# A change to a kernel

A Trainium2 kernel in raw Bass. Each change is traced through the code before it is run; then its result is given, and at the end why.

## The inputs

From the reference program:

~~~python
D_MODEL = 1024
BATCH = 1
SEQ = 256
DEPTH = 2
CHUNK = 64
Q_BLOCK = 128
N_A_LAYERS = DEPTH // 2
N_B_LAYERS = DEPTH - N_A_LAYERS
RWKV_HEAD = 64
RWKV_HEADS = D_MODEL // RWKV_HEAD
DECAY_LORA = 64
ICLR_LORA = 64
GATE_LORA = 160
LNX_EPS = 64e-5
MLA_HEADS = 16
QK_NOPE = 64
QK_ROPE = 32
V_HEAD = 64
Q_LORA = 384
KV_LORA = 256
ROPE_THETA = 10000.0
NEG_INF = -1e30
D_FF = 2816
CONV_W = 3
NORM_EPS = 1e-6
ROPE_THETA_2 = 500000.0
ROPE_FRACTION = 4
N_MIXERS = 2
DIFF_HEAD_DIM = 64
DIFF_HEADS = D_MODEL // (2 * DIFF_HEAD_DIM)
DIFF_V_DIM = 2 * DIFF_HEAD_DIM
DSA_HEAD_DIM = 64
DSA_HEADS = D_MODEL // DSA_HEAD_DIM
DSA_Q_RANK = D_MODEL // 4
IDX_HEADS = 8
IDX_DIM = 64
TOPK_MAX = 256
D_FF_2 = 4 * D_MODEL
N_DIFF_LAYERS = (DEPTH + 1) // 2
N_DSA_LAYERS = DEPTH // 2
_drawn_inputs = setup_inputs
def setup_inputs(seed=0):
    out = dict(first_inputs(seed))
    for name, value in second_inputs(seed + 1).items():
        if name != "x":
            out[name + "_2"] = value
    return out
def setup_inputs(seed=0):
    import zlib
    import numpy as np
    out = dict(_drawn_inputs(seed))
    spreads = {}
    factors = {'ffn_conv_b': 4.873,
     'a_w1': 6.473,
     'a_w2': 6.807,
     'norm_mix_2': 4.338,
     'norm_mlp_2': 3.507,
     'diff_q_norm_2': 8.0,
     'diff_k_norm_2': 8.0,
     'diff_lam_q1_2': 4.913,
     'diff_lam_k1_2': 8.0,
     'diff_subln_2': 5.899,
     'dsa_cq_norm_2': 7.153,
     'dsa_q_norm_2': 8.0,
     'dsa_k_norm_2': 8.0}
    for name, (base, spread) in spreads.items():
        noise = np.random.default_rng([zlib.crc32(name.encode()), seed]).standard_normal(out[name].shape)
        drawn = base * np.exp(spread * noise) if base else spread * noise
        out[name] = __import__('jax').numpy.asarray(drawn.astype(out[name].dtype))
    for name, factor in factors.items():
        out[name] = (out[name] * factor).astype(out[name].dtype)
    return out
~~~

## The kernel

This version passes the check below. Parts that the changes do not touch are left out, as marked.

~~~python
from contextlib import ExitStack
import math
import numpy as np
import concourse.bass as bass
from concourse import mybir
F32 = mybir.dt.float32
F32R = mybir.dt.float32r
I32 = mybir.dt.int32
ALU = mybir.AluOpType
ACT = mybir.ActivationFunctionType
AX_X = mybir.AxisListType.X
P = 128
T = 256
NT = T // P
D = 1024
KT = D // P
# ... lines 17 to 50 left out
CH = 64
NCK = T // CH
# ... lines 53 to 58 left out
def program(nc, d, out_d):
# ... lines 60 to 63 left out
    with ctx:
# ... lines 65 to 74 left out
        ps = ctx.enter_context(nc.psum_tensor("ps", [P, 8, 512], F32))
# ... lines 76 to 163 left out
        xs_rdy = sem("xs_rdy")
        wk = {n: sem("wk_" + n) for n in
              ["ang", "cs",
# ... lines 167 to 197 left out
        dn = {n: sem("dn_" + n) for n in
              ["hi", "lo",
               "h2", "l2",
# ... lines 201 to 299 left out
        for w, n in [("wo0", 2), ("ffn0", 11), ("wo1", 2), ("ffn1", 11), ("din", 6), ("wo2", 2),
                     ("mlp0", 8), ("sin", 5), ("wo3", 2), ("mlp1", 8)]:
            for c in range(n):
# ... lines 303 to 311 left out
                elif c == 0:
# ... lines 313 to 337 left out
        g2a_sb, g2b_sb = lo2[:, 2048:3072], lo2[:, 3072:4096]
# ... lines 339 to 341 left out
        AR = ARf.rearrange("p (k c j t) -> p k c j t", k=KT, c=NCK, j=2)
        ARg = ARf.rearrange("p (g j t) -> p g j t", g=KT * NCK, j=2)
        sigg = c(512)
# ... lines 345 to 351 left out
        lm = dl[:, T:T + KT * NCK]
# ... lines 353 to 387 left out
        E = [zs[:, 512 * i:512 * i + 512] for i in range(2)]
# ... lines 389 to 402 left out
        def head_rows(i):
            return slice(CH * i, CH * i + CH)
# ... lines 405 to 501 left out
        STEP_ENGINE = {"nb": "v", "sk": "v", "MT": "a", "rhs": "a", "y0": "a", "h1": "v", "h2": "v",
                       "h3": "v", "S": "v", "Y": "a"}
        BANKS = {"nb": 0, "MT": 0, "sk": 1, "rhs": 2, "h1": 2, "h3": 2, "S": 2, "y0": 3, "h2": 3,
                 "Y": 3}
        ORDER = [(l, name) for name in ("nb", "sk", "MT") for l in range(2)]
        for c_ in range(NCK):
            u_, more = 2 * c_, c_ < NCK - 1
            ORDER += [(u_ + l, name) for name in ("rhs", "y0") for l in range(2)]
            for name, then in (("h1", ("nb", 0)), ("h2", ("nb", 1)), ("h3", ("sk", 0))):
# ... lines 511 to 517 left out
            ORDER += [(u_ + l, "Y") for l in range(2)]
# ... lines 519 to 535 left out
        def _(sp):
# ... lines 537 to 598 left out
            for dst, src in [(w2_sb, d["a_w2"]), (a2_sb, d["a_a2"]), (g2a_sb, d["a_g2"][0:P, :]),
                             *[(g2b_sb[32 * c:32 * c + 32, :], d["a_g2"][P:GLORA, :]) for c in range(NCK)],
# ... lines 601 to 603 left out
                             *[(rows[head_rows(i), 4 * D:],
# ... lines 605 to 612 left out
            sp.wait_ge(wk["ex"], NCK)
# ... lines 614 to 637 left out
        def _(pe):
# ... lines 639 to 641 left out
            def turn16(name):
                if name in ("o1", "o3"):
                    pe.wait_ge(pre["ov"], {"o1": 16, "o3": 40}[name])
                for t in range(NT):
                    if name in XN:
                        pe.wait_ge(xn_rdy, 2 * XN[name] + t + 1)
                    for k in range(KT):
                        o = (k % 2) * T + t * P
                        dst = ps[:, tbank(name, k // 2), o:o + P]
                        if name in LATE:
                            if k == 0:
                                pe.wait_ge(x_done, x_at(NI[name] - 1, t, 1 - t))
                            elif t and k == KT // 2:
                                pe.wait_ge(x_done, x_at(NI[name] - 1, t))
                            last = nc.tensor.transpose(dst, x[:, t, k * P:(k + 1) * P], ident)
                        elif name in NI:
                            last = mm(dst, x[:, t, k * P:(k + 1) * P], diag[:, t, :],
                                      start=True, stop=True)
                            if t == 0 and k == KT - 1:
                                if name == "n0":
                                    warm(6)
                                else:
                                    keep(2, 0)
# ... lines 665 to 668 left out
            def turn_tokens():
                rdy = 2 * XN["o0"]
                for c in range(NCK):
                    pe.wait_ge(*((wk["gx"], 1), (xn_rdy, rdy + 1), (wk["gx"], 2), (xn_rdy, rdy + 2))[c])
                    for p in range(KT):
                        o = (p % 2) * T + c * CH
                        for i in range(2):
                            r = head_rows(i)
# ... lines 677 to 679 left out
                        if c == NCK - 1 and p % 2:
# ... lines 681 to 684 left out
            def keep(n, b):
                for _ in range(n):
                    mm(ps[:, b, 0:T], ident, con[:, 0:T], start=True, stop=True)
# ... lines 688 to 708 left out
            def split_slot(a, banks, name=None, done=None, between=None, inside=None):
                n = A[a][0][2]
                for half in range(2):
                    ks = range(4 * half, 4 * half + 4)
                    pe.wait_ge(ah_rdy, 2 * SPLIT[a] + half + 1)
                    def product(t, left, right, start=False, stop=False, ready=None, ks=ks):
                        for k in ks:
                            if ready is not None and name and t == 0 and k % 2 == 0:
                                pe.wait_ge(ready, 4 * TI[name] + k // 2 + 1)
                            ins = mm(ps[:, banks[t], 0:n], left[:, k, t * P:(t + 1) * P],
                                     right[:, half, (k % 4) * n:(k % 4) * n + n],
# ... lines 720 to 763 left out
            def ffn(w, nf):
# ... lines 765 to 783 left out
                def first(ch, half, single=False):
# ... lines 785 to 833 left out
                first(0, 1)
                second(0, 0, first_one=True)
                def step(ch, par):
                    if isinstance(ch, int) and ch == 0:
                        return
                    first(ch, 0)
                    second(ch + -1, 1)
                    first(ch, 1, single=isinstance(ch, int) and ch == NCH[w] - 1)
# ... lines 842 to 855 left out
            def bonus_part(b, p, c, i):
                o, s_ = c * KT + p, CON["sel"][0] + 14 + i
                return mm(ps[head_rows(i), b, o:o + 1], fm(hflat)[:, p, c * CH:c * CH + CH],
                          con[:, s_:s_ + 1], start=True, stop=True)
            def value_job(a, j, t, with_bonus=False):
# ... lines 861 to 867 left out
                for c2 in range(2):
                    c = 2 * t + c2
                    for k in range(KT):
# ... lines 871 to 873 left out
                            for q in range(2):
                                for i in range(2):
                                    ins = bonus_part(b2, k, 2 * c2 + q, i)
                            if c2 and k == KT - 1:
                                ins.then_inc(job_rdy, 1)
                        for i in range(2):
                            last = mm(ps[head_rows(i), b, c2 * 256:c2 * 256 + 256],
                                      xi[:, k, c * CH:c * CH + CH], w[:, :, i, :],
                                      start=(k == 0), stop=(k == KT - 1))
                last.then_inc(job_rdy, 1)
            def key_sums():
                pe.wait_ge(wk["sq"], 1)
                pe.wait_ge(wk["azo"], 1)
                for k in range(KT):
                    a0 = CON["sel"][0] + 14 - 2 * k
                    for j in range(4):
                        o = k * T + j * CH
                        last = mm(ps[32 * j:32 * j + 32, 0, 0:CH], con[:, a0:a0 + 32],
                                  xnflat[:, o:o + CH], start=(k == 0), stop=(k == KT - 1))
                last.then_inc(wk["ksum"], 1)
            def key_factors():
                pe.wait_ge(wk["kinv"], 1)
                pe.wait_ge(wk["azo"], 4)
                for k in range(KT):
                    for j in range(4):
                        r = slice(32 * j, 32 * j + 32)
                        last = mm(ps[:, j, k * CH:k * CH + CH], spread[r, k * P:(k + 1) * P],
                                  kinv[r, :], start=True, stop=True)
                last.then_inc(wk["kall"], 1)
            def block_products(half):
                if half == 0:
                    pe.wait_ge(wk["kkn"], 1)
                    pe.wait_ge(wk["nab"], 1)
                for c in (2 * half, 2 * half + 1):
                    for k in range(KT):
                        for i in range(2):
                            r = head_rows(i)
                            last = mm(ps[r, c, k * CH:k * CH + CH],
                                      fm(bT)[r, k, c * CH:c * CH + CH], AR[r, k, c, 0, :],
                                      start=True, stop=True)
                last.then_inc(wk["nsn"], 1)
            def block_rows(half):
                pe.wait_ge(picks_in, 16)
                pe.wait_ge(wk["nblk"], 2)
                if half:
                    pe.wait_ge(wk["nev"], 4)
                for b, widths in enumerate(COLUMNS):
                    for w in widths:
                        i = BLK - 1 - w
                        _b, o, _w = REP[i]
                        last = mm(ps[:, b, o - 512 * b:o - 512 * b + H * w],
                                  picks[:, i * P:(i + 1) * P], nblk[half][:, :, i + 1:BLK],
                                  start=True, stop=True)
                    last.then_inc(wk["nrep"], 1)
            def token_turn(b, src, c):
                for p in range(KT):
                    for i in range(2):
                        r = head_rows(i)
                        last = mm(ps[r, b, p * CH:p * CH + CH], fm(src)[r, p, c * CH:c * CH + CH],
                                  ident[r, CH * i:CH * i + CH], start=True, stop=True)
                return last
            pe.wait_ge(early_in, 16)
            warm(6)
            turn16("n0")
            pe.wait_ge(con_in, 16)
            keep(10, 7)
            a = a_at["lora"]
            wait_a(a)
            wl = 2 * LORA + GLORA
            j = J["lora"][0]
            b = job_bank(j)
            for k in range(KT):
                for i in range(2):
                    if k % 4 == 0:
                        pe.wait_ge(xs_rdy, 2 * (k // 4) + i + 1)
                    o = k * wl + i * LORA
                    last = mm(ps[i * LORA:(i + 1) * LORA, b, 0:T], ringA[:, a % 2, o:o + LORA],
                              fm(MIXES[i][1])[:, k, :], start=(k == 0), stop=(k == KT - 1))
            last.then_inc(job_rdy, 1)
            b = job_bank(j + 1)
# ... lines 954 to 960 stand in the diff
            for k in range(KT):
                o = k * wl + 2 * LORA + P
                for c in range(NCK):
# ... lines 964 to 969 stand in the diff
                    for i, (w, v) in enumerate(((kwh[:, s % 2, :], kxh), (kwh[:, s % 2, :], kxl),
                                                (kwl[s % 2][:, :], kxh))):
                        if q == 0:
                            pe.wait_ge(*((kp["wh"], s + 1), (kp["xl"], 1), (kp["wl"], s + 1))[i])
                            if i == 0:
                                pe.wait_ge(kp["xh"], 1)
                        for k in range(KT):
                            o = k * 256 + q * P
                            last = mm(ps[:, b, q * T:(q + 1) * T], w[:, o:o + P], v[:, k, :],
                                      start=(i == 0 and k == 0), stop=(i == 2 and k == KT - 1))
                last.then_inc(job_rdy, 1)
            pe.wait_ge(const_in, 16 * 12)
            pe.wait_ge(job_out, J["lora"][0] + 1)
            for s in range(4):
                b = job_bank(J["wz"][0] + s)
                for q in range(2):
                    k = 2 * s + q
                    for i, (wsb, b2, done) in enumerate(((w2_sb, b, job_rdy), (a2_sb, s, wk["az"]))):
                        last = mm(ps[:, b2, q * T:(q + 1) * T], wsb[:, k * P:(k + 1) * P],
                                  lT[i * LORA:(i + 1) * LORA, 0:T], start=True, stop=True)
                        if q:
                            last.then_inc(done, 1)
            pe.wait_ge(xs_rdy, 10)
            for s in range(4):
                feature_job(a_at["w_r"], J["r"][0], s, fm(MIXES[4][1]))
                if s == 0:
                    key_sums()
                if s == 1:
                    key_factors()
            for half in range(2):
                block_products(half)
            pe.wait_ge(xs_rdy, 12)
            value_job(a_at["w_v"], J["v"][0], 0)
            block_rows(0)
            value_job(a_at["w_v"], J["v"][0], 1)
            value_job(a_at["w_v"] + 1, J["v2"][0], 0, with_bonus=True)
            block_rows(1)
            value_job(a_at["w_v"] + 1, J["v2"][0], 1)
            j = J["bk"][0]
            pe.wait_ge(wk["ops"], 1)
            for src in (bT, k2):
                for c in range(2):
                    token_turn(job_bank(j), src, c).then_inc(job_rdy, 1)
                    j += 1
            pe.wait_ge(wk["nev"], 8)
            for m, src in enumerate((bT, k2)):
# ... lines 1016 to 1021 stand in the diff
                b = lane_bank(u, name)
                MT, NB, AK = L["MT"][c % 2], L["NB"][c % 2], L["AK"][c % 2]
                S = Sst[c % 2]
                if name == "nb":
                    if u >= 2:
                        need(u - 2, "MT")
                    elif u == 1:
                        pe.wait_ge(job_out, J["bk"][0] + 4)
                elif name == "MT":
                    need(u, "nb")
                    pe.wait_ge(wk["ex"], c + 1)
                elif name == "rhs":
                    need(u, "sk")
                    if c:
                        need(u - 2, "S")
                    elif l == 0:
                        pe.wait_ge(wk["btc"], 2)
                elif name == "y0":
                    need(u, "rhs")
                    if c:
                        need(u - 2, "Y")
                elif name == "h1":
                    need(u, "y0")
                    need(u, "MT")
                elif name == "h2":
                    need(u, "h1")
                elif name == "h3":
                    need(u, "h2")
                elif name in ("S", "Y"):
                    need(u, "h3")
                for q in range(4):
                    p = 4 * l + q
                    fq = slice(q * CH, q * CH + CH)
                    fp = slice(p * CH, p * CH + CH)
                    j0 = slice(2 * q * CH, 2 * q * CH + CH)
                    j1 = slice(2 * q * CH + CH, 2 * q * CH + 2 * CH)
                    v = chunk(vtok, c)[:, fp]
                    toks = slice(c * CH, c * CH + CH)
                    if name == "nb":
                        for i in range(2):
                            r = head_rows(i)
                            last = mm(ps[r, b, j0], fm(bT)[r, p, toks], AR[r, p, c, 1, :],
                                      start=True, stop=True)
                        for i in range(2):
                            r = head_rows(i)
                            last = mm(ps[r, b, j1], AR[r, p, c, 0, :], fm(bT)[r, p, toks],
                                      start=True, stop=True)
                    elif name == "sk":
                        for i in range(2):
                            r = head_rows(i)
                            last = mm(ps[r, b, 2 * q * CH:2 * q * CH + 2 * CH], fm(k2)[r, p, toks],
                                      AR[r, p, c, :, :].rearrange("p j t -> p (j t)"),
                                      start=True, stop=True)
                    elif name in ("MT", "y0", "h1", "h2", "h3"):
                        left, right = {"MT": (NB[:, j1], E[c % 2][:, fp]),
                                       "y0": (E[c % 2][:, fp], L["R"][:, fq]),
                                       "h1": (MT[:, fq], L["u0"][:, fq]),
                                       "h2": (MT[:, fq], L["ua"][:, fq]),
                                       "h3": (MT[:, fq], L["ub"][:, fq])}[name]
                        for i in range(2):
                            r = head_rows(i)
                            last = mm(ps[r, b, fq], left[r], right[r], start=True, stop=True)
                    elif name == "rhs":
                        if c:
                            for i in range(2):
                                r = head_rows(i)
                                mm(ps[r, b, fq], AR[r, p, c, 0, :], S[r, fp], start=True, stop=False)
                        for i in range(2):
                            r = head_rows(i)
                            last = mm(ps[r, b, fq], AK[r, j0], v[r], start=(c == 0), stop=True)
                    elif name == "S":
                        for i in range(2):
                            r = head_rows(i)
                            mm(ps[r, b, fq], btk_at(1, c)[r, fp], v[r], start=True, stop=False)
                        for i in range(2):
                            r = head_rows(i)
                            last = mm(ps[r, b, fq], btk_at(0, c)[r, fp], L["u1"][r, fq],
                                      start=False, stop=True)
                    else:
                        if c:
                            for i in range(2):
                                r = head_rows(i)
                                mm(ps[r, b, fq], AR[r, p, c, 1, :], S[r, fp], start=True, stop=False)
                        for i in range(2):
                            r = head_rows(i)
                            mm(ps[r, b, fq], AK[r, j1], v[r], start=(c == 0), stop=False)
                        for i in range(2):
# ... lines 1109 to 1129 stand in the diff
            out_proj(0)
            keep(7, 7)
            turn16("nf0")
            ffn("ffn0", 1)
            def small_turn(b0, src, kts, n):
                pe.wait_ge(pre["tsm"], n)
                for k in range(kts):
                    for t in range(NT):
                        o = (k % 2) * T + t * P
                        last = nc.tensor.transpose(ps[:, b0 + k // 2, o:o + P],
                                                   src[:, t, k * P:(k + 1) * P], ident)
                last.then_inc(dn["turn"], 1)
            def down(i, b0, w, hi, lo, hi_rdy, lo_rdy):
                n0 = 0 if i == 0 else 4 * TI["n1"]
                wh = MW[i][0].rearrange("p (k n) -> p k n", k=KT)
                wl = MW[i][2].rearrange("p (k n) -> p k n", k=KT)
                pe.wait_ge(dn["hi"], i + 1)
                rest, low = (hi, wl, None), (lo, wh, lo_rdy)
                parts = ((hi, wh, hi_rdy), rest, low) if i == 0 else ((hi, wh, hi_rdy), low, rest)
                for part in parts:
                    left, right, rdy = part
                    if rdy is None:
                        if i == 1:
                            small_turn(0, m_ckvn, 2, 1)
                        pe.wait_ge(dn["lo"], i + 1)
                    for t in range(NT):
                        for k in range(KT):
                            if rdy is not None and t == 0 and k % 2 == 0:
                                pe.wait_ge(rdy, n0 + k // 2 + 1)
                            last = mm(ps[:, b0 + t, 0:w], left[:, k, t * P:(t + 1) * P], right[:, k, :],
                                      start=(right is wh and left is hi and k == 0),
                                      stop=(part is parts[2] and k == KT - 1))
                        if part is parts[2]:
                            last.then_inc(dn["pe"], 1)
            def up(j0, w, cols_, hi, lo, wh, wl, n):
                for left, right, rdy in ((hi, wh, None), (lo, wh, dn["tl"]), (hi, wl, dn["lo"])):
                    if rdy is not None:
                        pe.wait_ge(rdy, n[0] if rdy is dn["tl"] else n[1])
                    for j in range(4):
                        if rdy is None:
                            job_bank(j0 + j)
                        t, o = j % 2, cols_[j // 2]
                        for k in range(len(wh)):
                            last = mm(ps[:, bank(j0 + j), 0:w], left[:, k, t * P:(t + 1) * P],
                                      right[k][:, o:o + w],
                                      start=(right is wh and left is hi and k == 0),
                                      stop=(right is wl and k == len(wh) - 1))
                        if right is wl:
                            last.then_inc(job_rdy, 1)
            def heads_turn(s0, n, src, h0):
                for s in range(s0, s0 + n):
                    if 4 <= s < 10:
                        pe.wait_ge(dn["kto"], s - 3)
                    for i in range(4):
                        h, t = h0 + 2 * (s - s0) + i // 2, i % 2
                        last = nc.tensor.transpose(ps[0:QD, turn_at(s), i * P:(i + 1) * P],
                                                   src[:, t, h, :], ident)
                    last.then_inc(dn["kt"], 1)
            def turn_blocks(j0, blocks):
                for jj in range((len(blocks) + 1) // 2):
                    b = job_bank(j0 + jj)
                    for i in range(2 * jj, min(2 * jj + 2, len(blocks))):
                        src, w = blocks[i]
                        for t in range(NT):
                            o = (i % 2) * T + t * P
                            last = nc.tensor.transpose(ps[0:w, b, o:o + P], src(t), ident)
                    last.then_inc(job_rdy, 1)
            def attend(layer, qt, kt, v, dv, softs, values=None, behind_first=None):
                _, pr, pT = soft(softs)
                diff = layer == 1
                per = 2 if diff else 1
                u0, h0 = 16 * layer, [0, 16, 24][layer]
                def scores(u):
                    if u0 + u >= 4:
                        pe.wait_ge(pre["s"], u0 + u - 3)
                    b = 2 + (u0 + u) % 4
                    q, k = qt(u), kt(u)
                    mm(ps[:, b, 0:P], q[:, 0:P], k[:, 0:P], start=True, stop=True)
                    mm(ps[:, b, P:3 * P], q[:, P:T], k[:, :], start=True, stop=True
                       ).then_inc(pre["sc"], 1)
# ... lines 1210 to 1242 left out
                for h in range(heads):
                    if diff and h == heads - 2:
                        keep(3, 3)
# ... lines 1246 to 1253 left out
            keep(6, 7)
            turn16("n1")
            down(0, 0, KV_LORA + QK_ROPE, h2h, h2l, dn["h2"], dn["l2"])
# ... lines 1257 to 1291 left out
            keep(7, 7)
            turn16("nf1")
            ffn("ffn1", 1)
            keep(6, 7)
# ... lines 1296 to 1306 left out
            def value_part(half, left, right, first=False, last=None):
                a = a_at["din"] + 5
                for t in range(NT):
                    if first and t == 1:
                        pe.wait_ge(job_out, last_job(V5[1]) + 1)
                    for k in range(4 * half, 4 * half + 4):
                        o = (k % 4) * 512
                        ins = mm(ps[:, V5[t], :], left[:, k, t * P:(t + 1) * P],
                                 right[:, half, o:o + 512], start=(first and k == 0),
# ... lines 1316 to 1320 left out
            def values(part):
# ... lines 1322 to 1325 left out
                elif part == 1:
# ... lines 1327 to 1338 left out
            value_part(0, hTh, Ah, first=True)
# ... lines 1340 to 1351 left out
            keep(6, 3)
# ... lines 1353 to 1393 left out
            for j, off in ((J["uqx"][0], 1024), (J["uqq"][0], 0), (J["uqq"][0] + 2, 512)):
                for t in range(NT):
                    b = job_bank(j + t)
                    for left, right in ((s_cqTh, s_uqh), (s_cqTh, s_uql), (s_cqTl, s_uqh)):
                        if left is s_cqTl:
                            pe.wait_ge(uq["cl"], 1)
                        for k in range(2):
                            last = mm(ps[:, b, :], left[:, k, t * P:(t + 1) * P],
                                      right[:, k, off:off + 512],
                                      start=(right is s_uqh and left is s_cqTh and k == 0),
                                      stop=(left is s_cqTl and k == 1))
# ... lines 1405 to 1408 left out
            keep(2, job_bank(J["k3"][0]))
# ... lines 1410 to 1421 left out
        def _(act):
# ... lines 1423 to 1529 left out
            def ffn(w, gelu, then=None, norm_name=None):
# ... lines 1531 to 1533 left out
                def step(ch, par):
                    last = isinstance(ch, int) and ch == NCH[w] - 1
                    for half in range(2):
# ... lines 1537 to 1558 left out
                        elif not last:
# ... lines 1560 to 1609 left out
            act.wait_ge(xs_rdy, 8)
            nc.scalar.copy(kxh[:, :, :], fm(MIXES[3][1])).then_inc(kp["xh"], 1)
            job(j + 1, lambda p: A_(sigg[:, 0:T], p[:, 0:T], ACT.Sigmoid),
                lambda p: A_(sigg[:, T:T + CH], p[:, T:T + CH], ACT.Sigmoid))
# ... lines 1614 to 1618 left out
            A_(cs2[:, :, :, :], cs2[:, :, :, :], ACT.Sin).then_inc(wk["cs"], 1)
# ... lines 1620 to 1640 left out
            def even_blocks(half):
                act.wait_ge(wk["nsn"], half + 1)
                for b in range(4):
                    r = slice(32 * b, 32 * b + 32)
# ... lines 1645 to 1691 left out
            for u, name in ORDER:
# ... lines 1693 to 1696 left out
                dst = {"MT": L["MT"][c % 2], "rhs": L["R"], "y0": L["u0"],
                       "Y": chunk(ytok, c)[:, l * 256:l * 256 + 256]}[name]
                act.wait_ge(wk["mm"], PE_N[u, name])
                nc.scalar.copy(dst, ps[:, lane_bank(u, name), 0:256]).then_inc(wk["cpa"], 1)
                if (u, name) == (1, "Y"):
                    prime(ACT.Sqrt)
                elif (u, name) in ((5, "MT"), (7, "MT")):
                    gn_square(c - 2)
                elif (u, name) in ((3, "Y"), (5, "Y")):
                    gn_root(c - 1)
                elif (u, name) == (7, "y0"):
# ... lines 1708 to 1710 left out
            act.wait_ge(wk["g"], NCK)
# ... lines 1712 to 1775 left out
            for b in range(4):
# ... lines 1777 to 1780 left out
                last.then_inc(dn["h2"], 1)
# ... lines 1782 to 1858 left out
            for s in range(5):
# ... lines 1860 to 1865 left out
                elif s == 4:
# ... lines 1867 to 1950 left out
        def _(pool):
# ... lines 1952 to 2037 left out
            pool.wait_ge(wk["cs"], 1)
# ... lines 2039 to 2054 left out
        def _(dve):
# ... lines 2056 to 2164 left out
            def ffn(w, layer=None, then=None):
# ... lines 2166 to 2183 left out
                def conv(ch, half):
# ... lines 2185 to 2188 left out
                    if direct is None:
                        gate = gup[:, 0, :]
                        sums(ch, half, gup)
                    else:
                        gate = direct[:, 0, :]
# ... lines 2194 to 2197 left out
                    V.tensor_scalar(o, gate, colx(cw, f + 2 * F), colx(cb, f), ALU.mult, ALU.add
                                    ).then_inc(wk["cv"], 1)
                    dve.wait_ge(wk["cv"], n)
                    V.scalar_tensor_tensor(o[:, 1:T], gate[:, 0:T - 1], colx(cw, f + F), o[:, 1:T],
                                           ALU.mult, ALU.add).then_inc(wk["cv"], 1)
                    dve.wait_ge(wk["cv"], n + 1)
                    V.scalar_tensor_tensor(o[:, 2:T], gate[:, 0:T - 2], colx(cw, f), o[:, 2:T],
                                           ALU.mult, ALU.add).then_inc(gc_rdy, 1)
                def step(ch, par):
                    last = isinstance(ch, int) and ch == NCH[w] - 1
                    for half in range(2):
# ... lines 2209 to 2255 left out
                        elif not last:
# ... lines 2257 to 2268 left out
            def mix(n_, half):
# ... lines 2270 to 2274 left out
                last.then_inc(xs_rdy, 1)
# ... lines 2276 to 2327 left out
            for s in range(4):
# ... lines 2329 to 2335 left out
                o = slice(512 * s, 512 * s + 512)
# ... lines 2337 to 2349 left out
            lms = lm.rearrange("p (k c) -> p k c", c=NCK)
            L4 = Lc.rearrange("p (k c t) -> p k c t", c=NCK, t=CH)
# ... lines 2352 to 2378 left out
            def odd_blocks(half):
                dve.wait_ge(wk["neven"], half + 1)
                for b in range(4):
                    r = slice(32 * b, 32 * b + 32)
# ... lines 2383 to 2386 left out
                        ps[r, 2 * half:2 * half + 2, :].rearrange("p c (k n) -> p c k n", k=KT)[
                            :, :, :, o:o + BLK])
                last.then_inc(wk["nblk"], 1)
            def solve_first():
                for i in range(BLK - 1):
                    b, o, w = REP[i]
                    dve.wait_ge(wk["nev"], b + 1)
                    pr = nprod[:, 0:H * w].rearrange("p (h n) -> p h n", h=H)
                    link(V.tensor_tensor(pr, nrep[:, o:o + H * w].rearrange("p (h n) -> p h n", h=H),
                                         X[:, 0, :, i:i + 1].to_broadcast([P, H, w]), ALU.mult))
                    ins = V.tensor_tensor(X[:, 0, :, i + 1:BLK], X[:, 0, :, i + 1:BLK], pr, ALU.add)
                    if i < BLK - 2:
                        link(ins)
                ins.then_inc(wk["nsol"], 1)
                dve.wait_ge(wk["nsol"], 1)
            def r_products(s):
                dve.wait_ge(job_out, J["r"][0] + s + 1)
                for k in (2 * s, 2 * s + 1):
                    last = V.scalar_tensor_tensor(hT[:, k, :], fm(rT)[:, k, :], col("r_k", k),
                                                  fm(k2)[:, k, :], ALU.mult, ALU.mult)
                return last
            for s in range(3):
                r_products(s)
            for half in range(2):
                odd_blocks(half)
            r_products(3).then_inc(wk["rkp"], 1)
            dve.wait_ge(wk["rkp"], 1)
            link(V.tensor_tensor(k2, k2, eN, ALU.mult))
            dve.wait_ge(wk["exp"], 4)
            V.tensor_tensor(r5, r5, by_chunk(rT), ALU.mult).then_inc(wk["ops"], 1)
            dve.wait_ge(wk["ops"], 1)
            solve_first()
            dve.wait_ge(wk["clr"], 1)
            def groups(ap):
                return ap.rearrange("p (g v) -> p g v", v=64)
            def gn_sums(c):
                return gs_[:, 8 * c:8 * c + 8]
            def gn_mean(c):
                dve.wait_ge(*EV_N[2 * c + 1, "Y"])
                g = gn_sums(c)
                link(V.tensor_reduce(g, groups(chunk(ytok, c)), AX_X, ALU.add))
                return V.tensor_scalar(g, g, 1.0 / HD, None, ALU.mult)
            def gn_squares(c):
                V.tensor_reduce(gn_sums(c), groups(dl), AX_X, ALU.add).then_inc(ss_rdy, 1)
            def gn_rstd(c):
                dve.wait_ge(sd_rdy, SD["lnxc%d" % c] + 1)
                return V.reciprocal(gn_sums(c), gs_[:, 32 + 8 * c:40 + 8 * c])
            def gate(c):
                dve.wait_ge(wk["yn"], c + 1)
                dve.wait_ge(wk["g"], c + 1)
                V.tensor_tensor(chunk(xnflat, c), chunk(ytok, c), ps[:, c, :], ALU.mult
                                ).then_inc(xn_rdy if c % 2 else wk["gx"], 1)
            for u, name in ORDER:
                if STEP_ENGINE[name] != "v":
                    continue
                c, l = divmod(u, 2)
                L = lanes[l]
                p2 = ps[:, lane_bank(u, name), 0:256]
                dve.wait_ge(wk["mm"], PE_N[u, name])
                if name in ("nb", "sk"):
                    dst, m = (L["NB"], "incl") if name == "nb" else (L["AK"], "strict")
                    last = V.copy_predicated(
                        dst[c % 2].rearrange("p (q j t) -> p q j t", q=4, j=2), bc(mask(m, 2), 1, 4),
                        ps[:, lane_bank(u, name), :].rearrange("p (q j t) -> p q j t", q=4, j=2))
                elif name == "S":
                    new = Sst[(c + 1) % 2][:, l * 256:l * 256 + 256]
                    decay = bc(cl3[:, 4 * l:4 * l + 4, c], 2, 64)
                    if c:
                        link(V.tensor_tensor(L["tmp"], Sst[c % 2][:, l * 256:l * 256 + 256], p2, ALU.add))
                        last = V.tensor_tensor(groups(new), groups(L["tmp"]), decay, ALU.mult)
                    else:
                        last = V.tensor_tensor(groups(new), groups(p2), decay, ALU.mult)
                else:
                    dst = {"h1": "ua", "h2": "ub", "h3": "u1"}[name]
                    last = V.tensor_tensor(L[dst], L["u0"], p2, ALU.add)
                last.then_inc(wk["cpv"], 1)
                if (u, name) in ((3, "S"), (5, "S")):
                    gn_mean(c - 1).then_inc(wk["mean"], 1)
                    dve.wait_ge(wk["sqr"], c)
                    gn_squares(c - 1)
# ... lines 2467 to 2486 stand in the diff
            for c in (2, 3):
                gate(c)
            rest_slot(a_at["wo0"], 0)
            turned_split("o0")
            rest_slot(a_at["wo0"], 1)
            for half in range(2):
                rest_slot(a_at["wo0"] + 1, half)
            ffn_start("ffn0", 0)
            res_norm(0, "g0_res", "nf0")
            norm("nf0", [1])
            turned_split("nf0", "g0_ffn")
            ffn_start("ffn0", 1)
            ffn("ffn0", 0)
            def rest_m(i):
                dve.wait_ge(dn["hi"], i + 1)
                V.tensor_tensor(MW[i][2], MW[i][1], MW[i][0].bitcast(F32), ALU.subtract
                                ).then_inc(dn["lo"], 1)
            res_late(1, "g0_fres")
            rest_m(0)
            def attend(layer, dv, softs, scale, add):
                s_, pr, _ = soft(softs)
                diff = layer == 1
                u0, h0 = 16 * layer, [0, 16, 24][layer]
                def out(h):
                    dve.wait_ge(pre["o"], h0 + h + 1)
                    b = out_bank(h0, h, diff)
                    for t in range(NT):
                        dst = xn[:, t, h * dv:(h + 1) * dv]
                        src = ps[:, b, t * dv:(t + 1) * dv]
                        r = 128 + (4 if diff else 2) * h + t
                        ins = V.tensor_scalar(dst, src, st[:, r:r + 1], None, ALU.mult)
                    ins.then_inc(pre["ov"], 1)
                def combine(h):
                    u = 2 * h
                    dve.wait_ge(pre["e"], u0 + u + 2)
                    r = st[:, 128 + 4 * h:132 + 4 * h]
                    sums = st[:, 96 + 2 * u:100 + 2 * u]
                    link(V.reciprocal(r, sums))
                    link(V.scalar_tensor_tensor(r[:, 2:4], r[:, 2:4], d_lam[:, 5:6], sums[:, 0:2],
                                                ALU.mult, ALU.mult))
                    V.scalar_tensor_tensor(pr[:, u % 4, 0:P], pr[:, u % 4 + 1, 0:P], r[:, 2:3],
                                           pr[:, u % 4, 0:P], ALU.mult, ALU.add)
                    V.scalar_tensor_tensor(pr[:, u % 4, P:384], pr[:, u % 4 + 1, P:384], r[:, 3:4],
                                           pr[:, u % 4, P:384], ALU.mult, ALU.add
                                           ).then_inc(pre["p"], 1)
                for u in range(16):
                    dve.wait_ge(pre["sc"], u0 + u + 1)
                    if u >= 3:
                        dve.wait_ge(pre["e"], u0 + u - 2)
                    s1 = s_[:, (u0 + u) % 3, :]
                    for i, (lo, hi) in enumerate(((0, P), (P, 384))):
                        ins = V.tensor_tensor_reduce(
                            s1[:, lo:hi], ps[:, 2 + (u0 + u) % 4, lo:hi], add[:, lo:hi],
                            -scale if scale else st[:, 192 + 16 * i + u:193 + 16 * i + u],
                            -PAD, ALU.add, ALU.min, st[:, 64 + 2 * u + i:65 + 2 * u + i])
                    ins.then_inc(pre["s"], 1)
                    if diff:
                        if u % 2 and u >= 3:
                            combine(u // 2 - 1)
                            if u >= 7:
                                out(u // 2 - 3)
                    elif u >= 2:
                        h = u - 2
                        dve.wait_ge(pre["e"], u0 + h + 1)
                        link(V.reciprocal(st[:, 128 + 2 * h:130 + 2 * h], st[:, 96 + 2 * h:98 + 2 * h]))
                        if h:
                            out(h - 1)
                if diff:
                    combine(7)
                    out(5)
                    out(6)
                    out(7)
                else:
                    for h in (14, 15):
                        dve.wait_ge(pre["e"], u0 + h + 1)
                        link(V.reciprocal(st[:, 128 + 2 * h:130 + 2 * h], st[:, 96 + 2 * h:98 + 2 * h]))
                        out(h - 1)
                    out(15)
                dve.wait_ge(pre["ov"], h0 + 16 // (2 if diff else 1))
            def rms_tiles(name, src, n, at, dst, scale=None):
# ... lines 2567 to 2591 left out
            for b in range(4):
                dve.wait_ge(dn["h2"], b + 1)
# ... lines 2594 to 2631 left out
            for q in range(4):
                if q % 2 == 0:
                    heads_out(2 * q, m_KT, 4 * q)
                for t in range(NT):
                    dve.wait_ge(job_out, J["qu"][0] + 2 * q + t + 1)
                    c1, s1 = bc(cos1[:, t, :], 1, 4), bc(sin1[:, t, :], 1, 4)
                    hs = slice(4 * q, 4 * q + 4)
# ... lines 2639 to 2788 left out
            for r in range(TOPK // 8):
                if r == 4:
                    head_sums(1, s_sq, 4)
                elif r == 6:
# ... lines 2793 to 2903 left out
~~~

## The check

Each version is built for the chip and then run in the instruction-level simulator with its race detector on. The run must end, and the outputs must be finite and agree with the reference within bounds. A version can fail by a data race, a semaphore race, a deadlock, NaN or inf, wrong values, a read of memory that it has not written, or a refusal by the build. The simulator fills memory that was never written with NaN and refuses most reads of bytes that still belong to an earlier tile.

## Change 1, to the kernel above

~~~diff
--- before.py
+++ after.py
@@ -954,7 +954,7 @@
             xi = fm(MIXES[2][1])
             for k in range(KT):
                 if k % 4 == 0:
-                    pe.wait_ge(xs_rdy, 5 + k // 4)
+                    pe.wait_ge(xs_rdy, 3 + k // 4)
                 o = k * wl + 2 * LORA
                 mm(ps[:, b, 0:T], ringA[:, a % 2, o:o + P], xi[:, k, :],
                    start=(k == 0), stop=(k == KT - 1))
@@ -964,6 +964,7 @@
                     last = mm(ps[32 * c:32 * c + 32, b, T:T + CH], ringA[:, a % 2, o:o + 32],
                               xi[:, k, c * CH:c * CH + CH], start=(k == 0), stop=(k == KT - 1))
             last.then_inc(job_rdy, 1)
+            keep(8, 7)
             for s in range(4):
                 b = job_bank(J["k"][0] + s)
                 for q in range(2):
@@ -1016,6 +1017,21 @@
                 token_turn(2 + m, src, 2).then_inc(wk["bt"], 1)
             def need(u, name):
                 pe.wait_ge(*EV_N[u, name])
+            def gate_part(c, i, left, right, first):
+                return mm(ps[head_rows(i), c, :], left,
+                          right.rearrange("p (k i n) -> p k i n", k=KT, i=2)[:, :, i, :],
+                          start=first, stop=not first)
+            def gates_wide(cs):
+                for c in cs:
+                    for i in range(2):
+                        gate_part(c, i, sigg[:, c * CH:c * CH + CH], g2a_sb, True)
+            def gates_narrow(cs):
+                for i in range(2):
+                    for c in cs:
+                        r = slice(32 * c, 32 * c + 32)
+                        last = gate_part(c, i, sigg[r, T:T + CH], g2b_sb[r], False)
+                        if i:
+                            last.then_inc(wk["g"], 1)
             for u, name in ORDER:
                 c, l = divmod(u, 2)
                 L = lanes[l]
@@ -1109,21 +1125,13 @@
                             r = head_rows(i)
                             last = mm(ps[r, b, fq], NB[r, j0], L["u1"][r, fq], start=False, stop=True)
                 last.then_inc(wk["mm"], 1)
-            def gate_part(c, i, left, right, first):
-                return mm(ps[head_rows(i), c, :], left,
-                          right.rearrange("p (k i n) -> p k i n", k=KT, i=2)[:, :, i, :],
-                          start=first, stop=not first)
-            for c in range(NCK):
-                if c == NCK - 1:
-                    need(6, "Y")
-                for i in range(2):
-                    gate_part(c, i, sigg[:, c * CH:c * CH + CH], g2a_sb, True)
-            for i in range(2):
-                for c in range(NCK):
-                    r = slice(32 * c, 32 * c + 32)
-                    last = gate_part(c, i, sigg[r, T:T + CH], g2b_sb[r], False)
-                    if i:
-                        last.then_inc(wk["g"], 1)
+                if (u, name) == (7, "h1"):
+                    gates_wide((0, 1))
+                elif (u, name) == (7, "h2"):
+                    gates_narrow((0, 1))
+            need(6, "Y")
+            gates_wide((2, 3))
+            gates_narrow((2, 3))
             need(7, "Y")
             turn_tokens()
             keep(3, 3)
@@ -2467,20 +2475,20 @@
                     gn_rstd(c - 1).then_inc(wk["rstd"], 1)
                     if c == 2:
                         gn_mean(2).then_inc(wk["mean"], 1)
-                elif (u, name) == (7, "h2"):
+                elif (u, name) == (7, "h1"):
                     dve.wait_ge(wk["sqr"], 3)
                     gn_squares(2)
-                elif (u, name) == (7, "h3"):
+                elif (u, name) == (7, "h2"):
                     gn_rstd(2).then_inc(wk["rstd"], 1)
+            for c in range(2):
+                gate(c)
             link(gn_mean(3))
             y3 = chunk(ytok, 3)
             link(V.tensor_tensor(groups(y3), groups(y3), bc(gn_sums(3), 2, 64), ALU.subtract))
             link(V.tensor_tensor(dl, y3, y3, ALU.mult))
             gn_squares(3)
-            gate(0)
             link(gn_rstd(3))
             link(V.tensor_tensor(groups(y3), groups(y3), bc(gn_sums(3), 2, 64), ALU.mult))
-            gate(1)
             link(V.tensor_tensor(y3, y3, row("lnx_w")[:, 0:512], ALU.mult))
             dve.wait_ge(wk["yn"], 4)
             link(V.tensor_tensor(y3, y3, bv3, ALU.add))
~~~

### Trace

1. The hunks in order.
 - PE lora gate job: the wait before reading `xi = fm(MIXES[2][1])` goes from `xs_rdy` 5 and 6 to 3 and 4.
 - PE: `keep(8, 7)` is added after the second lora job and writes bank 7, columns 0 to 255.
 - PE: `gate_part` moves up. New `gates_wide` and `gates_narrow` write banks 0 to 3 and increment `wk["g"]`.
 - PE: chunks 0 and 1 are issued after steps (7, h1) and (7, h2). Chunks 2 and 3 follow `need(6, "Y")`.
 - DVE: `gn_squares(2)` moves from (7, h2) to (7, h1), and `gn_rstd(2)` from (7, h3) to (7, h2). `gate(0)` and `gate(1)` move ahead of `gn_mean(3)`.

2. What does `xs_rdy` count? The visible increment is the last line of the DVE's `mix(n_, half)`: `last.then_inc(xs_rdy, 1)`. One call handles one mix and one half, so six mixes by two halves give 12. The consumers agree. ACT waits for 8 before copying `fm(MIXES[3][1])`, PE waits for 10 before the `r` jobs on `MIXES[4]`, and for 12 before the value jobs.

3. Run the first lora job. At k=0, i=0 it waits for 1; at k=0, i=1 for 2. At k=4, i=0 it waits for 3; at k=4, i=1 for 4. It reads all of `MIXES[0]` and `MIXES[1]`, four (mix, half) pieces, by count 4. In the passing version these waits must cover all four pieces, so the first four increments are exactly those pieces. No slot among the first four is left for `MIXES[2]`, whose halves are therefore at 5 and 6 or later.

4. Run the changed loop. At k=0 it waits for `xs_rdy >= 3`; at k=4, for 4. PE has already passed a wait for 4 in the preceding job, so both new waits hold nothing back. The matmul `mm(ps[:, b, 0:T], ringA[...], xi[:, k, :], ...)` for k=0 to 3 then reads the buffer that DVE fills before the fifth increment, and k=4 to 7 the part filled before the sixth.

5. Could another wait order this read? Between the jobs stands only `b = job_bank(j + 1)`, which concerns a bank's evacuation, and `wait_a(a)` was for weights. The following narrow loop reads `xi` again; its printed lines hold no `xs_rdy` wait. ACT's `act.wait_ge(xs_rdy, 8)` is on another queue. DVE and PE have independent instruction streams, and the Trainium skill's architecture page says that they synchronize only through semaphores. Nothing orders DVE's write of `MIXES[2]` before PE's read. The order of the `mix` calls is in left-out lines, but step 3 fixes it from the printed waits.

6. What would be read? If PE arrives early, it reads bytes that DVE is writing or has yet to write: stale content of that buffer, perhaps NaN. Whether the buffer had an earlier user is not printed. The unordered pair exists on every schedule.

7. `keep(8, 7)`: is bank 7 held by a live job? The bank rotation in `job_bank` is left out. `keep(10, 7)` ran just before the lora jobs. If lora used bank 7, an evacuation could collide; the bank numbers are not shown, so this stays undecided.

8. Gates into banks 0 and 1 after (7, h1): are those banks free? `BANKS` gives nb and MT bank 0, and sk bank 1. `lane_bank` is left out; the question is the last reads of the chunk 3 steps. PE step MT of 6 or 7 does `need(u, "nb")`, rhs does `need(u, "sk")`, and h1 does `need(u, "MT")`. At (7, h1) PE has passed all of these for u=6 and u=7, so both banks are evacuated whichever lane owns them. (7, h2) and h3 use banks 3 and 2 of a lane, not 0 or 1.

9. Gates into banks 2 and 3: the Y step had `need(u, "h3")` for 6 and 7, covering bank 2. `need(6, "Y")` now precedes both, covering bank 3 of lane 0. If lane 1 is offset by four banks, its Y bank is untouched, and `need(7, "Y")` follows as before.

10. Accumulation and counts. In each bank `gates_wide` opens rows 0 to 63 and 64 to 127 with `start=True`, in distinct quadrants, and `gates_narrow` adds with `start=False`. No other write enters banks 0 or 1 between. `wk["g"]` rises for c=0, 1, then 2, 3; MATMULs complete in program order, so `gate(c)` waiting for c+1 gets its own bank. ACT's `wait_ge(wk["g"], NCK)` still sees 4. Each narrow matmul uses row slice `32 * c` in its own bank c, so different row tiles do not share one.

11. The DVE moves: can they block? After (7, h1) DVE waits for `sqr` 3. ACT's branch for (7, y0) comes earlier in its order, but its body is left out. `gn_rstd(2)` now waits for `sd_rdy` before h3 of lane 0 is evacuated. If ACT's root for chunk 2 stood behind a Y copy, that would be a cycle; if it stands in the (7, y0) branch, ACT gets `ss_rdy` from the moved `gn_squares(2)` and proceeds. The deciding lines are left out.

12. `gate(0)` and `gate(1)` earlier: each waits for `yn` c+1 and `g` c+1. The increments remain `gx` then `xn_rdy`, in the order `turn_tokens` consumes. They read banks 0 and 1 while PE works in 2 and 3, so no bank is shared.

13. Weighing. The gate reordering closes where its lines are printed; the chunk 2 root and the bank of `keep(8, 7)` stay open. The lowered `xs_rdy` wait is certain and comes first in the program: PE reads the third mix with no order against the DVE writes. The forecast is a data race on that SBUF buffer, ahead of any NaN or wrong value from the same early read.

Verdict before the run: it fails with a data race (chance of passing: 4 in 100).

### Result

The version failed with a data race.

~~~text
RaceCondition: Single-core race (core 0)
READ(arena_52) without proper synchronization with prior op WRITE(arena_52) which is DVE instruction #29, but this READ is only synchronized with DVE instructions through #28.
Prior Instruction I-9675 : DVE TensorScalarPtr out=[dt.float32@arena_52_set+16384:[[21632, 128], [1, 256]]] in=[dt.float32@arena_52_set+4096:[[21632, 128], [1, 256]], dt.float32@cols_55_set+112:[[348, 128], [1, 1]], dt.float32@hT_53_set:[[2048, 128], [1, 256]]] op0=AluOpType.mult reverse0=False op1=AluOpType.add reverse1=False apply_transpose=False is_tensor_scalar_addr=False is_scalar_tensor_tensor=True is_tensor_tensor_scan=False negate_second_output=False 
Current Instruction I-703 :  PE Matmult wait:S[xs_rdy]>=3 out=[dt.float32@ps_set+2560:[[4096, 128], [1, 256]]] in=[dt.float32@arena_52_set+16384:[[21632, 128], [1, 256]], dt.float32@ringA_49_set+128:[[8192, 128], [1, 128]]] start_tensor_calc=True stop_tensor_calc=False tile_size=(128, 128) tile_position=(0, 0) 
~~~

## Trying a fix

Steps 4 and 5 found this fault. The message's PE Matmult, waiting `xs_rdy` >= 3, reads `arena_52_set+16384` with `ringA_49_set+128`, the third mix, ordered only through DVE instruction #28; #29 writes it. The wait must again be for 5, then 6.

~~~diff
--- before.py
+++ after.py
@@ -955,5 +955,5 @@
             for k in range(KT):
                 if k % 4 == 0:
-                    pe.wait_ge(xs_rdy, 3 + k // 4)
+                    pe.wait_ge(xs_rdy, 5 + k // 4)
                 o = k * wl + 2 * LORA
                 mm(ps[:, b, 0:T], ringA[:, a % 2, o:o + P], xi[:, k, :],
~~~

Counts 5 and 6 cover the two halves of the third mix, as in the passing version, so the read of `arena_52` is ordered again. The gates and `keep(8, 7)` stay. What the race may have hidden is the bank of `keep(8, 7)` and the chunk 2 root, whose lines are left out: ACT likely does that root at (7, y0), ahead of the Y copies. The printed waits free banks 0 to 3, so a pass is more likely. Chance of passing: 86 in 100.

The patched version passed the check.

The pass confirms that waits for 5 and 6 order PE's reads of the third mix; the patched version was not run on a chip. The patch cures the fault and adds no order beyond that of the passing kernel. It gives up only the lowered waits. `keep(8, 7)`, the split gates and the moved DVE steps ran together, so none is proven alone. The forecast's place for the chunk 2 root was a guess at left-out lines.

## Why change 1 failed

The deciding rule is in the architecture page of the Trainium skill: engines run in parallel and synchronize only through semaphores. A wait for a count that PE has already passed adds no order. Before the change, `5 + k // 4` covered one half of the third mix at k=0 and the other at k=4. A chip would be exposed too, because PE could multiply stale or half-written mix data (not run).

The trace in hindsight. The forecast was right, by the right cause. Steps 3 to 5 decided it, and they hold.

Step 3 inferred the order of the `mix` calls, which are left out; the message and the pass agree with it. Steps 7, 9 and 11 left doubts on left-out lines, and steps 8 and 10 lean on `lane_bank`, also left out. The patched version keeps `keep(8, 7)`, the split gates and the moved `gn_squares(2)` and `gn_rstd(2)`. The simulator therefore finds no race or deadlock there, which does not settle the chip. In the message the second job's output, +2560 with 512 elements per bank, lies in bank 5, not 7.

To carry over. When a wait threshold on a counting semaphore is lowered, find the increment that follows the last write the reader needs. Unless something else orders that write, the wait must reach that count. The increments that earlier waits account for help to find it. If the same engine has already passed the new value, the wait adds no order.
